# A change to a kernel

A Trainium2 kernel in raw Bass. Each change is traced through the code before it is run; then its result is given, and at the end why.

## The inputs

From the reference program:

~~~python
D_MODEL = 1024
BATCH = 1
SEQ = 256
DEPTH = 1
MOBA_HEAD_DIM = 64
MOBA_HEADS = (D_MODEL // 2) // MOBA_HEAD_DIM
MOBA_WIDTH = MOBA_HEADS * MOBA_HEAD_DIM
MOBA_BLOCK = 256
MOBA_TOPK = 3
Q_BLOCK = 128
GLA_HEADS = 4
GLA_VAL_DIM = (D_MODEL // 2) // GLA_HEADS
GLA_KEY_DIM = GLA_VAL_DIM // 2
GLA_VWIDTH = GLA_HEADS * GLA_VAL_DIM
GLA_KWIDTH = GLA_HEADS * GLA_KEY_DIM
GLA_GATE_RANK = 16
GLA_GATE_TAU = 16.0
GLA_CHUNK = 64
MIX_WIDTH = MOBA_WIDTH + GLA_VWIDTH
IN_COLS = 3 * MOBA_WIDTH + 2 * GLA_KWIDTH + 2 * GLA_VWIDTH + GLA_GATE_RANK
D_FF = 256 * ((8 * D_MODEL // 3 + 255) // 256)
CONV_WIDTH = 3
ROPE_THETA = 10000.0
EPS = 1e-6
MIX_WIDTH_2 = 256
CONV_K = 3
GMLP_GROUPS = 4
GMLP_CHUNK = 128
HEAD_DIM = 64
SB_HEADS = MIX_WIDTH_2 // HEAD_DIM
FOX_HEADS = MIX_WIDTH_2 // HEAD_DIM
N_BRANCH = 4
FFN_HIDDEN = -(-8 * D_MODEL // (3 * 256)) * 256
N_IN = sum(IN_SPLIT_SIZES)
_drawn_inputs = setup_inputs
def setup_inputs(seed=0):
    out = dict(first_inputs(seed))
    for name, value in second_inputs(seed + 1).items():
        if name != "x":
            out[name + "_2"] = value
    return out
def setup_inputs(seed=0):
    import zlib
    import numpy as np
    out = dict(_drawn_inputs(seed))
    spreads = {}
    factors = {'gla_norm_g': 4.744,
     'ffn_norm_g': 3.013,
     'conv_b': 3.082,
     'gmlp_ln_g_2': 5.066,
     'gmlp_ln_b_2': 22.05,
     'fox_q_norm_g_2': 7.994,
     'fox_k_norm_g_2': 8.0,
     'b_spatial_2': 2.783,
     'norm_ffn_g_2': 2.798}
    for name, (base, spread) in spreads.items():
        noise = np.random.default_rng([zlib.crc32(name.encode()), seed]).standard_normal(out[name].shape)
        drawn = base * np.exp(spread * noise) if base else spread * noise
        out[name] = __import__('jax').numpy.asarray(drawn.astype(out[name].dtype))
    for name, factor in factors.items():
        out[name] = (out[name] * factor).astype(out[name].dtype)
    return out
~~~

## The kernel

This version passes the check below. Parts that the changes do not touch are left out, as marked.

~~~python
from contextlib import ExitStack
import numpy as np
import concourse.bass as bass
from concourse import mybir
ALU = mybir.AluOpType
ACT = mybir.ActivationFunctionType
F32 = mybir.dt.float32
F32R = mybir.dt.float32r
AX_X = mybir.AxisListType.X
P = 128
T = 256
TT = T // P
# ... lines 13 to 16 left out
HD = 64
# ... lines 18 to 20 left out
GLA_H, GLA_K, GLA_V = 4, 64, 128
GLA_KW, GLA_VW, GATE_RANK, GATE_TAU = GLA_H * GLA_K, GLA_H * GLA_V, 16, 16.0
# ... lines 23 to 46 left out
GLA_LEVELS = [0, 128, 64, 32, 16, 8, 4, 2, 1]
LEVEL_SLAB = {n: max(2, i + 1) for i, n in enumerate(GLA_LEVELS)}
# ... lines 49 to 71 left out
def build(nc, x_in, slabs_in, vec_in, cst_in, out):
    with ExitStack() as ctx:
# ... lines 74 to 120 left out
        def s(name):
            if name not in S:
                S[name] = sem(name)
            return S[name]
# ... lines 125 to 128 left out
        class Chain:
# ... lines 130 to 133 left out
            def step(self, eng, ins):
                ins.then_inc(self.sem, 1)
                self.n += 1
                eng.wait_ge(self.sem, self.value())
# ... lines 138 to 150 left out
        def tenant(name, bank, gives_back=1):
            filled, freed = sum(n > 0 for n in tenants[bank]), sum(tenants[bank])
            tenants[bank].append(gives_back)
            lease[name] = (bank, filled + 1, freed, gives_back)
        def bank(name):
            return ps[:, lease[name][0], :]
        def full(name):
            return bank_full[lease[name][0]], lease[name][1]
        def fills(name):
            return bank_full[lease[name][0]], 1
        def frees(name):
            return bank_free[lease[name][0]], 1
        def given_back(name):
            b, _, before, gives_back = lease[name]
            return bank_free[b], before + gives_back
        def take_bank(pe, name):
            b, _, n, _ = lease[name]
            if n:
                pe.wait_ge(bank_free[b], n)
        for q in range(4):
            tenant(f"n0_{q}", 4 + q, 2)
        tenant("gg", 3)
        tenant("z", 2, 2)
# ... lines 174 to 180 stand in the diff
        tenant("go0", 4)
        tenant("go1", 3)
# ... lines 183 to 189 stand in the diff
        for q in range(4):
            tenant(f"w1_{q}", q, 0)
        for q in range(4):
            tenant(f"n1_{q}", 4 + q, 2)
        FREE = {"ffn1": 2, "ffn2": 1}
        ffn_lease = {}
        def ffn_tenants(k):
            for q in range(4):
                tenant(f"{k}_acc{q}", q, 0)
# ... lines 199 to 203 left out
        for q in range(4):
            tenant(f"n2_{q}", 4 + q, 2)
        for n, b in (("sq", 0), ("sk", 1), ("sv", 0), ("fq", 6), ("fk", 7), ("fv", 1), ("cc", 0), ("cx", 1), ("cb", 0),
                     ("u", 1), ("v", 0)):
            tenant(n, b, 2 if n in ("fq", "fk") else 1)
        for i, n in enumerate(EARLY):
            tenant(n, (i + 1) % 2)
        for hh in range(4):
            tenant(f"ss{hh}", 2 + hh % 2)
            tenant(f"sr{hh}", 5)
            if hh % 2 == 0:
                tenant(f"so{hh // 2}", 4)
        tenant("fqs", 2)
        tenant("fks", 3)
        tenant("f", 5)
        for hh in range(FOX_H):
# ... lines 220 to 280 left out
        qT, kT = piece(11520, 4, T), piece(12544, 4, T)
        mv = piece(13568, TT, 2, 256)
# ... lines 283 to 286 left out
        pt1 = [piece(3584 + 384 * j, 384) for j in range(2)]
# ... lines 288 to 292 left out
        zs, ea, Lt, wt = ([piece(at + 384 * j, 384) for j in range(2)] for at in (0, 768, 1536, 2304))
        fsq = [piece(3072 + 512 * j, 2, T) for j in range(2)]
        sgl = [piece(4096 + 1024 * j, 2, 512) for j in range(2)]
        sqT, skT = piece(7168, 2, T), piece(7680, 2, T)
        sv = piece(8192, TT, 256)
        fqp, fkp = piece(5632, FOX_H, T), piece(9216, FOX_H, T)
        fv = piece(10240, TT, 256)
# ... lines 300 to 305 left out
        pt2 = [piece(13568 + 384 * j, 384) for j in range(2)]
# ... lines 307 to 311 left out
        def merged(t, m):
            return t[:, :, :].rearrange("p k c -> p (k c)")[:, 512 * (m % 2):512 * (m % 2) + 512]
        levels_after = {k: [L for L in GLA_LEVELS if LEVEL_SLAB[L] == k] for k in range(2, 10)}
        def small_parts(dst):
            small = V("small").rearrange("p (k c) -> p k c", k=KT)
# ... lines 317 to 332 stand in the diff
        @block.sync
        def _(sp):
            for tt in range(TT):
                sp.dma_start(h[:, tt, :], x_in[tt * P:(tt + 1) * P, :]).then_inc(s(f"x{tt}_in"), 16)
                if tt == 0:
# ... lines 338 to 359 left out
        def _(pool):
            me = Chain("pool_step")
# ... lines 362 to 385 left out
            pool.wait_ge(*given_back("gk"))
            pool.wait_ge(s("gates_summed"), 1)
            for i, L in enumerate(GLA_LEVELS[1:]):
                if i >= 2:
                    pool.wait_ge(*full(f"lev{GLA_LEVELS[i - 1]}_1"))
# ... lines 391 to 395 left out
                pool.tensor_tensor(d[:, :, 0:L], mid, g[:, :, 0:L], ALU.subtract).then_inc(s("level_diff"), 1)
# ... lines 397 to 411 left out
        def _(act):
            me = Chain("act_step")
# ... lines 414 to 437 left out
            def norm_turned(n):
                for kt in range(KT):
                    act.wait_ge(*full(f"n{n}_{kt // 2}"))
                    act.activation(xhi[:, kt, :], bank(f"n{n}_{kt // 2}")[:, kt % 2 * T:(kt % 2 + 1) * T], ACT.Copy,
                                   scale=V(f"ng{n}")[:, kt:kt + 1]).then_inc(s("xhi_made"), 1)
            def evacuate(name, dst, func=ACT.Copy, scale=1.0):
                act.wait_ge(*full(name))
# ... lines 445 to 447 left out
                return act.activation(dst, src, func, scale=scale).then_inc(*frees(name))
# ... lines 449 to 459 left out
            act.wait_ge(*full("gg"))
            act.activation(ggT[0:GATE_RANK, :], bank("gg")[0:GATE_RANK, 0:T], ACT.Copy).then_inc(*frees("gg"))
            evacuate("gq", gqT, scale=SCALE)
            act.wait_ge(*full("z"))
            for c in range(2):
                act.activation(zb[:, c, :], bank("z")[:, c * T:(c + 1) * T], ACT.Identity,
                               bias=V("bgate")[:, c:c + 1]).then_inc(*frees("z"))
            act.wait_ge(*given_back("z"))
            me.step(act, act.activation(za, zb, ACT.Abs))
            me.step(act, act.activation(ze, za, ACT.Exp, scale=-1.0))
            act.activation(za, ze, ACT.Ln, bias=1.0).then_inc(s("z_ln"), 1)
# ... lines 471 to 473 left out
            def decay(i):
                act.wait_ge(s("level_diff"), i + 1)
                act.activation(Dl[i % 2], Dl[i % 2], ACT.Exp, scale=1.0 / GATE_TAU).then_inc(s("decay"), 1)
            def diag01():
                for par in range(2):
                    act.wait_ge(*full(f"lev128_{par}"))
                    act.activation(Acat[:, par::2, 1, :], bank(f"lev128_{par}")[:, 0:256].rearrange(
                        "p (a b) -> p a b", a=2), ACT.Copy).then_inc(*frees(f"lev128_{par}"))
            def softmax_head(hh, pre, pex):
                act.wait_ge(s("max_made"), hh + 1)
                c = 48 + 8 * (hh % 2)
                if hh >= 2:
                    act.wait_ge(*full(turned_name(hh - 2)))
                act.activation(pex[hh % 2][:, 0:128], bank(f"{pre}{hh % 8}")[:, 0:128], ACT.Exp, scale=SCALE,
                               bias=st[:, c:c + 1], accum_out=st[:, c + 2:c + 3]).then_inc(s("exp_made"), 1)
                act.activation(pex[hh % 2][:, 128:384], bank(f"{pre}{hh % 8}")[:, 128:384], ACT.Exp, scale=SCALE,
                               bias=st[:, c + 1:c + 2], accum_out=st[:, c + 3:c + 4])\
# ... lines 491 to 493 left out
            def turned_probs(hh, pt):
                name = turned_name(hh)
                act.wait_ge(*full(name))
                if hh % 8 >= 2:
                    act.wait_ge(*pv_done(hh - 2))
                act.activation(pt[hh % 2], bank(name)[:, 0:384], ACT.Copy).then_inc(*frees(name))
            def head_out(name, chunk):
                act.wait_ge(*full(name))
                act.activation(yhi[:, chunk, :], bank(name)[:, 0:T], ACT.Copy).then_inc(s("head_hi"), 1)
            def gla_norm(j):
                act.wait_ge(*full(f"gs{j}"))
                act.activation(orr[j], bank(f"gs{j}").rearrange("p (a b) -> p a b", a=2), ACT.Ln,
                               scale=1.0 / GLA_V, bias=eps).then_inc(*frees(f"gs{j}"))
                act.wait_ge(*given_back(f"gs{j}"))
                act.activation(orr[j], orr[j], ACT.Exp, scale=-0.5).then_inc(s("o_rstd"), 1)
# ... lines 509 to 517 left out
            for k in range(2, 12):
                name = IN1[k]
                if name in ROPED:
                    if ropes >= 2:
                        act.wait_ge(s("roped"), ropes - 1)
                    ropes += 1
                evacuate(name, DST[name])
                if k == 10:
                    for j in range(2):
                        act.wait_ge(*full(f"go{j}"))
# ... lines 528 to 545 left out
            act.wait_ge(*given_back("gr1"))
# ... lines 547 to 565 left out
            def ffn_step(k, f, i=None):
# ... lines 567 to 570 left out
                par = f % 2
                for j in range(2):
# ... lines 573 to 575 left out
                    if k == "ffn1":
                        for c in range(2):
# ... lines 578 to 583 left out
                            act.activation(yb[par][:, 2 * j + c, :], hidden(k, f, j)[:, c * T:(c + 1) * T],
                                           ACT.Identity, scale=sc, bias=bi).then_inc(s("tap2"), 1)
                    elif j == 0:
                        act.activation(sil[par], hidden(k, f, 0), ACT.Silu).then_inc(hidden_free(k, f, 0)[0], 1)
                if k == "ffn1":
                    act.wait_ge(*hidden_free(k, f, 0, i))
                    act.activation(sil[par], yb[par][:, 0:2, :].rearrange("p a b -> p (a b)"),
# ... lines 591 to 596 left out
                act.activation(yhi[:, 2 * par:2 * par + 2, :].rearrange("p a b -> p (a b)"), gt[par],
# ... lines 598 to 610 left out
            rnd(b2 + 1)
            norm_stats(2)
            norm_turned(2)
            rnd(b2 + 2)
            def y_hi(k, chunk, src, wait):
                act.wait_ge(*wait)
# ... lines 617 to 623 stand in the diff
                act.activation(ea[i % 2], wt[i % 2], ACT.Ln, bias=1.0).then_inc(s("stick_ln"), 1)
            def stick_b(i):
                act.wait_ge(*given_back(f"sr{i}"))
                act.activation(wt[i % 2], zs[i % 2], ACT.Exp).then_inc(s("stick_w"), 1)
            def fox_square(j):
                act.wait_ge(*full(("fq", "fk")[j]))
                act.activation(fsq[j], bank(("fq", "fk")[j]).rearrange("p (a b) -> p a b", a=2),
                               ACT.Square).then_inc(s("f_sq"), 1)
            def fox_norms():
                for j, n in enumerate(("fqs", "fks")):
                    act.wait_ge(*full(n))
                    act.activation(frs[j], bank(n).rearrange("p (a b) -> p a b", a=2), ACT.Ln,
                                   scale=1.0 / HD, bias=eps).then_inc(*frees(n))
                    act.wait_ge(*given_back(n))
                    act.activation(frs[j], frs[j], ACT.Exp, scale=-0.5).then_inc(s("f_rstd"), 1)
            def forget_gates():
                act.wait_ge(*full("f"))
                act.activation(fz, bank("f")[:, 0:T], ACT.Identity, bias=V("bf")).then_inc(*frees("f"))
                act.wait_ge(*given_back("f"))
                me.step(act, act.activation(lsa, fz, ACT.Abs))
                me.step(act, act.activation(lse, lsa, ACT.Exp, scale=-1.0))
                act.activation(lsa, lse, ACT.Ln, bias=1.0).then_inc(s("f_ln"), 1)
# ... lines 646 to 650 left out
            for k in range(19):
                if k >= 11:
                    early_gate(k - 11)
                elif IN2[k] in ("sq", "sk", "sv", "fv", "cc", "u", "v"):
                    evacuate(IN2[k], {"sq": sqT, "sk": skT, "sv": sv, "fv": fv, "cc": cc, "u": uT, "v": vt}[IN2[k]])
# ... lines 656 to 666 left out
                if k == 7:
                    act.wait_ge(*given_back("cx"))
                    for c in range(2):
                        act.activation(yv[:, c, :], xc[:, c, :], ACT.Copy,
                                       scale=V("wc2")[:, 4 + c:5 + c]).then_inc(s("yv_tap"), 1)
# ... lines 672 to 680 left out
                if k == 14:
                    act.wait_ge(*given_back("v"))
# ... lines 683 to 716 left out
        def _(dve):
            me = Chain("dve_step")
# ... lines 719 to 781 left out
            def level_scores(L):
                m = C(C_LEV + 128 * MASKED_LEVELS.index(L)).unsqueeze(1).broadcast_to([P, 4, P])
                for par in range(2):
                    dve.wait_ge(*full(f"lev{L}_{par}"))
                    src = bank(f"lev{L}_{par}").rearrange("p (a b) -> p a b", a=4)
                    if L == 0:
                        for blk in range(2):
                            ins = dve.tensor_tensor(Acat[:, par::2, 2 * blk, :], src[:, blk::2, :], m[:, 0:2, :],
                                                    ALU.mult)
                        ins.then_inc(*frees(f"lev{L}_{par}"))
                    else:
                        tmp = tmpm[par]
                        dve.tensor_tensor(tmp, src, m, ALU.mult).then_inc(*frees(f"lev{L}_{par}"))
                        dve.wait_ge(*given_back(f"lev{L}_{par}"))
                        for blk in range(2):
                            ins = dve.tensor_tensor(Acat[:, par::2, 2 * blk, :], Acat[:, par::2, 2 * blk, :],
                                                    tmp[:, blk::2, :], ALU.add)
                        ins.then_inc(s("scores_added"), 1)
                        dve.wait_ge(s("scores_added"), 2 * (MASKED_LEVELS.index(L) - 1) + par + 1)
            def rope(i, name, dst):
                dve.wait_ge(*given_back(name))
                me.step(dve, dve.tensor_tensor(dst, qpre[i % 2], C(C_COS, T).unsqueeze(1).broadcast_to([P, 2, T]), ALU.mult))
                dve.wait_ge(*full(name + "r"))
                dve.tensor_tensor(mrot, two(name + "r"), C(C_SIN, T).unsqueeze(1).broadcast_to([P, 2, T]),
                                  ALU.mult).then_inc(*frees(name + "r"))
                dve.wait_ge(*given_back(name + "r"))
                dve.tensor_tensor(dst, dst, mrot, ALU.add).then_inc(s("roped"), 1)
            def masked_max(hh, name):
                dve.wait_ge(*full(name))
# ... lines 811 to 818 left out
            def probs(hh, name, pex):
                c = 48 + 8 * (hh % 2)
                dve.wait_ge(s("exp_made"), hh + 1)
                dve.wait_ge(*given_back(name))
# ... lines 823 to 832 left out
            def gla_norm(j):
# ... lines 834 to 836 left out
                for c in range(2):
                    hh = 2 * j + c
                    ins = dve.scalar_tensor_tensor(out=orr[j][:, c, :], in0=orr[j][:, c, :],
# ... lines 840 to 880 left out
            def ffn_step(k, f, i=None):
# ... lines 882 to 885 left out
                par = f % 2
                for j in range(2):
                    for n in splits[j:j + 1] + (splits[2:] if j else []):
                        res(n, i)
                    if k == "ffn1":
                        for c in range(2):
# ... lines 892 to 895 left out
                            for tap in (1, 0):
# ... lines 897 to 901 left out
                                ins = dve.scalar_tensor_tensor(out=dst[:, o:], in0=src[:, 0:T - o], scalar=w,
# ... lines 903 to 912 left out
                else:
                    dve.wait_ge(*hidden_free(k, f, 0, i))
                    dve.wait_ge(*hidden_full(k, f, 1, i))
                    dve.tensor_tensor(gt[par], hidden(k, f, 1), sil[par], ALU.mult).then_inc(hidden_free(k, f, 1)[0], 1)
# ... lines 917 to 922 left out
            def ffn(k):
                ffn_step(k, 0)
                ffn_step(k, 1)
                with dve.Fori(0, FFN_PAIRS) as i:
                    me.loop(i, 8 if k == "ffn1" else 0)
                    ffn_step(k, 2, i)
                    ffn_step(k, 3, i)
                    me.end(FFN_PAIRS)
# ... lines 931 to 943 left out
            def stick_scores(i):
                dve.wait_ge(*full(f"ss{i}"))
                if i >= 2:
                    dve.wait_ge(s("stick_w"), i - 1)
                z = bank(f"ss{i}")
                dve.scalar_tensor_tensor(out=halves(zs[i % 2]), in0=halves(z[:, 0:384]), scalar=SCALE,
                                         in1=C(C_STN).unsqueeze(1).broadcast_to([P, 2, P]), op0=ALU.mult, op1=ALU.add)
                dve.tensor_scalar(zs[i % 2][:, 128:256], z[:, 128:256], SCALE, None, ALU.mult).then_inc(*frees(f"ss{i}"))
            def stick_soft(i):
                dve.wait_ge(s("stick_ln"), i + 1)
                dve.scalar_tensor_tensor(out=Lt[i % 2], in0=zs[i % 2], scalar=0.0, in1=ea[i % 2], op0=ALU.max,
                                         op1=ALU.add).then_inc(s("stick_soft"), 1)
            def stick_arg(i):
                dve.wait_ge(*full(f"sr{i}"))
                dve.tensor_tensor(zs[i % 2], zs[i % 2], bank(f"sr{i}")[:, 0:384], ALU.subtract)\
                   .then_inc(*frees(f"sr{i}"))
            def fox_normed(j):
                dve.wait_ge(s("f_rstd"), j + 1)
                dve.wait_ge(s("fox_filled"), 2)
                name, dst = ("fq", "fk")[j], (fqp, fkp)[j]
                for par in range(2):
                    r = slice(64 * par, 64 * par + 64)
                    dve.scalar_tensor_tensor(out=dst[r, par::2, :], in0=two(name)[r], scalar=V(name + "g")[r],
                                             in1=frs[j][r], op0=ALU.mult, op1=ALU.mult).then_inc(*frees(name))
            def forget_sums():
                dve.wait_ge(s("f_ln"), 1)
                me.step(dve, dve.scalar_tensor_tensor(out=lse, in0=fz, scalar=0.0, in1=lsa, op0=ALU.min,
                                                      op1=ALU.subtract))
                me.step(dve, dve.tensor_tensor_scan(lsa, onesT, lse, 0.0, ALU.mult, ALU.add))
                for par in range(2):
                    o = 64 * (1 - par)
                    for dst, at, scale in ((fqp, o, 1.0 / SCALE), (fkp, o + 32, -1.0 / SCALE)):
                        ins = dve.tensor_scalar(dst[at:at + 2, par::2, :],
                                                lsa[at:at + 2, :].unsqueeze(1).broadcast_to([2, 2, T]), scale, None,
# ... lines 978 to 997 left out
            def layer_norm():
                dve.wait_ge(s("v_rstd"), 1)
                for tt in range(TT):
                    ins = dve.scalar_tensor_tensor(out=vn[:, tt, :], in0=vn[:, tt, :], scalar=st[:, 30 + tt:31 + tt],
# ... lines 1002 to 1005 left out
            def spatial_gate():
                dve.wait_ge(*full("gm"))
# ... lines 1008 to 1010 left out
                for a in range(2):
                    ins = dve.tensor_tensor(yb4[:, a], gm[:, a], bsp[:, a, :].unsqueeze(1).broadcast_to([P, 2, P]),
                                            ALU.add)
                ins.then_inc(*frees("gm"))
                dve.wait_ge(*given_back("gm"))
                dve.tensor_tensor(vt, vt, uT, ALU.mult).then_inc(s("yb_made"), 1)
            dve.memset(onesT, 1.0)
            for k in range(19):
# ... lines 1019 to 1022 left out
                if k == 7:
                    dve.wait_ge(*given_back("cc"))
                    dve.wait_ge(*full("cx"))
                    dve.tensor_tensor(xc, two("cx"), cc, ALU.mult).then_inc(*frees("cx"))
                if k == 8:
                    conv_taps()
                    dve.wait_ge(*full("cb"))
# ... lines 1030 to 1058 left out
            for m in range(4):
                res_to(AT[("mix2", f"l3_{m}")] + 3)
                for n in range(N_BRANCH):
# ... lines 1062 to 1066 left out
                    else:
                        dve.wait_ge(*given_back(f"l{n}_{m}"))
                        gate = sgl[m % 2][:, n - 2, :]
                    dve.wait_ge(*full(f"br{m}_{n}"))
# ... lines 1071 to 1074 left out
                    if n:
                        dve.wait_ge(*given_back(f"br{m}_{n}"))
                        ins = dve.tensor_tensor(macc[m % 2], macc[m % 2], dst, ALU.add)
# ... lines 1078 to 1093 left out
        def _(pe):
# ... lines 1095 to 1097 left out
            def turn(n):
# ... lines 1099 to 1102 left out
                for tt in range(TT):
                    pe.wait_ge(s("diag_made"), 2 * n + tt + 1)
                    for kt in range(KT):
                        o = bank(f"n{n}_{kt // 2}")[:, kt % 2 * T + tt * P:kt % 2 * T + (tt + 1) * P]
                        mm = pe.matmul(o, src[:, tt, kt * P:(kt + 1) * P], diag[:, tt, :], start=True, stop=True)
                        if tt == TT - 1 and kt % 2:
                            mm.then_inc(*fills(f"n{n}_{kt // 2}"))
            def turned(n, kt):
                if n is not None and kt % 2 == 0:
                    pe.wait_ge(*given_back(f"n{n}_{kt // 2}"))
# ... lines 1113 to 1118 left out
            def feature_major(o, n, norm=None):
                hi, lo = slab_views(n, KT)
                for c in range(2):
                    for kt in range(KT):
                        turned(norm if c == 0 else None, kt)
                        cc_ = slice(c * P, (c + 1) * P)
                        mm = three(o[:, c * T:(c + 1) * T], hi[:, kt, cc_], lo[:, kt, cc_], xhi[:, kt, :],
                                   xlo[:, kt, :], kt == 0, kt == KT - 1)
                return mm
            def token_major(o, n):
                hi, lo = slab_views(n, KT)
                for tt in range(TT):
                    for kt in range(KT):
                        t_ = slice(tt * P, (tt + 1) * P)
                        mm = three(o[:, tt * 256:(tt + 1) * 256], xhi[:, kt, t_], xlo[:, kt, t_], hi[:, kt, :],
                                   lo[:, kt, :], kt == 0, kt == KT - 1)
                return mm
            def project(stage, name, how, norm=None):
# ... lines 1137 to 1140 left out
                ins.then_inc(*fills(name))
            def small_product(name, cols, norm=None):
                take_bank(pe, name)
                pe.wait_ge(s("small_lo"), 2)
                for kt in range(KT):
                    turned(norm, kt)
                    mm = three(bank(name)[:, 0:T], smh[:, kt, cols], sml[:, kt, cols], xhi[:, kt, :], xlo[:, kt, :],
                               kt == 0, kt == KT - 1)
                mm.then_inc(*fills(name))
            def out_slab(n, chunks, yh, yl, accs, first, last):
                hi, lo = slab_views(n, 2)
                for q in range(4):
                    tt, nh = q // 2, q % 2
                    for j in range(2):
                        mm = three(accs[q], yh[:, chunks[j], tt * P:(tt + 1) * P], yl[:, chunks[j], tt * P:(tt + 1) * P],
                                   hi[:, j, nh * 512:(nh + 1) * 512], lo[:, j, nh * 512:(nh + 1) * 512],
                                   first and j == 0, last and j == 1)
                    if last and q == 1:
                        mm.then_inc(s("first_tile_out"), 1)
# ... lines 1160 to 1168 left out
            pe.wait_ge(*given_back("gg"))
            for c in range(2):
                mm = pe.matmul(bank("z")[:, c * T:(c + 1) * T], V("wup")[0:GATE_RANK, c * P:(c + 1) * P],
                               ggT[0:GATE_RANK, :], start=True, stop=True)
            mm.then_inc(*fills("z"))
            project("in1", "gk", feature_major)
            def level(L):
                if L:
                    i = GLA_LEVELS.index(L) - 1
                    pe.wait_ge(s("level_scaled"), i + 1)
                    q_, k_ = Dl[i % 2], Kl[i % 2]
                else:
                    pe.wait_ge(*given_back("gq"))
                    pe.wait_ge(*given_back("gk"))
                    q_, k_ = gqT, gkT
                for par in range(2):
                    take_bank(pe, f"lev{L}_{par}")
                    o, r = bank(f"lev{L}_{par}"), slice(64 * par, 64 * par + 64)
                    for c in range(2):
                        if L == 128:
                            mm = pe.matmul(o[:, c * P:(c + 1) * P], k_[r, c, 0:P], q_[r, c, P:T], start=True, stop=True)
                        else:
                            for blk in range(2):
                                b = slice(blk * P, (blk + 1) * P)
                                mm = pe.matmul(o[:, (2 * c + blk) * P:(2 * c + blk + 1) * P], k_[r, c, b], q_[r, c, b],
                                               start=True, stop=True)
                    mm.then_inc(*fills(f"lev{L}_{par}"))
            def rotate(name):
                take_bank(pe, name + "r")
                pe.wait_ge(*given_back(name))
# ... lines 1199 to 1230 stand in the diff
                    take_bank(pe, name)
                cols = slice((hh % 2) * GLA_V, (hh % 2 + 1) * GLA_V)
                pe.matmul(bank(name)[:, o:o + T], gv[:, 0, hh // 2, cols],
                          Acat[:, hh, 0:2, :].rearrange("p a b -> p (a b)"), start=True, stop=False)
                mm = pe.matmul(bank(name)[:, o + P:o + T], gv[:, 1, hh // 2, cols], Acat[:, hh, 2, :], start=False,
                               stop=True)
                if hh % 2:
                    mm.then_inc(*fills(name))
            def gla_sums(j):
                take_bank(pe, f"gs{j}")
                pe.wait_ge(s("o_sq"), j + 1)
                pe.matmul(bank(f"gs{j}"), ones, osq[j].rearrange("p a b -> p (a b)"), start=True, stop=True)\
                  .then_inc(*fills(f"gs{j}"))
            for k in range(2, 12):
                name = IN1[k]
                project("in1", name, token_major if name[1] == "v" else feature_major)
                if k == 10:
                    pe.wait_ge(s("scores_added"), 2 * (len(MASKED_LEVELS) - 1))
                    pe.wait_ge(*given_back("lev128_1"))
                    pe.wait_ge(*given_back("gv1"))
                    for hh in range(GLA_H):
                        gla_values(hh)
                if k == 11:
                    for j in range(2):
# ... lines 1255 to 1272 stand in the diff
                if c == 0:
                    for q in range(4):
                        take_bank(pe, f"w1_{q}")
                if k < 2:
                    pe.wait_ge(*given_back(f"mo{2 * k + 1}"))
                else:
                    pe.wait_ge(s("gy_lo"), k - 1)
                pe.wait_ge(lo_made, s_ + 1)
                out_slab(s_, (2 * k, 2 * k + 1), yhi, ylo, [bank(f"w1_{q}") for q in range(4)], c == 0,
# ... lines 1282 to 1294 stand in the diff
            def ffn_up(k, f, i=None):
                norm = {"ffn1": 1, "ffn2": 3}[k]
                n = AT[(k, f"g{f}")]
                for j in range(2):
                    if i is not None or f >= 2 or ffn_lease[k][2 * (f % 2) + j][1]:
                        pe.wait_ge(*hidden_free(k, f, j, i, done=False))
                    pe.wait_ge(lo_made, n + j + 1 if i is None else n + j + 1 + 6 * i)
                    feature_major(hidden(k, f, j), n + j, norm if (f, j) == (0, 0) else None).then_inc(hidden_full(k, f, j)[0], 1)
            def ffn_down(k, f, i=None):
                n = AT[(k, f"d{f}")]
                if f == 0:
                    for q in range(4):
                        take_bank(pe, f"{k}_acc{q}")
                pe.wait_ge(s(f"g_lo_{k}"), f + 1 if i is None else f + 1 + 2 * i)
                pe.wait_ge(lo_made, n + 1 if i is None else n + 1 + 6 * i)
                par = f % 2
                out_slab(n, (2 * par, 2 * par + 1), yhi, ylo, [bank(f"{k}_acc{q}") for q in range(4)], f == 0,
                         f == FF - 1)\
                    .then_inc(down_used[k], 1)
            def ffn(k):
# ... lines 1315 to 1320 left out
                        ffn_down(k, f - 1, i)
                ffn_up(k, FF - 3)
                ffn_down(k, FF - 4)
                ffn_up(k, FF - 2)
                ffn_up(k, FF - 1)
                for f in range(FF - 3, FF):
# ... lines 1327 to 1339 stand in the diff
                pe.wait_ge(s("stick_soft"), i + 1)
# ... lines 1341 to 1350 stand in the diff
                pe.wait_ge(*given_back("fk"))
                pe.wait_ge(s("forget_made"), 1)
                o = bank(name)
# ... lines 1354 to 1363 stand in the diff
                pe.wait_ge(s("f_sq"), j + 1)
                pe.matmul(bank(name), C(C_HEAD), fsq[j].rearrange("p a b -> p (a b)"), start=True, stop=True)\
                  .then_inc(*fills(name))
            def spatial_gate():
                take_bank(pe, "gm")
                pe.wait_ge(s("v_normed"), 1)
                wsp = V("wsp").rearrange("p (a b) -> p a b", a=4)
                for g in range(4):
                    r = slice(64 * (g % 2), 64 * (g % 2) + 64)
                    for c in range(2):
                        at = (g // 2) * T + c * P
                        mm = pe.matmul(bank("gm")[r, at:at + P], vn[:, c, g * 64:(g + 1) * 64], wsp[:, g, :],
                                       start=True, stop=True)
                mm.then_inc(*fills("gm"))
            for k, name in enumerate(IN2 + EARLY):
                how = token_major if name in ("sv", "fv", "v") else feature_major
                project("in2", name, how, 2 if k == 0 else None)
# ... lines 1381 to 1402 stand in the diff
                n = AT[("mix2", f"o{m}")]
                if m == 0:
                    for q in range(4):
                        take_bank(pe, f"w2_{q}")
                pe.wait_ge(s("merged_lo"), m + 1)
# ... lines 1408 to 1411 left out
            for m in range(4):
# ... lines 1413 to 1416 left out
                if m == 0:
                    pe.wait_ge(s("y_lo"), 2)
                    pe.wait_ge(*given_back("so1"))
                    pe.wait_ge(*given_back("fo1"))
                hi, lo = [t[:, n_ % SPLIT, :].rearrange("p (n k c) -> p n k c", n=4, k=2) for t in (hiw, low)]
                for n in range(N_BRANCH):
                    take_bank(pe, f"br{m}_{n}")
                    for c in range(2):
                        for k in range(2):
                            c_ = slice(c * P, (c + 1) * P)
                            mm = three(bank(f"br{m}_{n}")[:, c * T:(c + 1) * T], hi[:, n, k, c_], lo[:, n, k, c_],
                                       yhi[:, 2 * n + k, :], ylo[:, 2 * n + k, :], k == 0, k == 1)
                    mm.then_inc(*fills(f"br{m}_{n}"))
# ... lines 1430 to 1450 left out
    for n, L in enumerate(MASKED_LEVELS):
# ... lines 1452 to 1543 left out
~~~

## The check

Each version is built for the chip and then run in the instruction-level simulator with its race detector on. The run must end, and the outputs must be finite and agree with the reference within bounds. A version can fail by a data race, a semaphore race, a deadlock, NaN or inf, wrong values, a read of memory that it has not written, or a refusal by the build. The simulator fills memory that was never written with NaN and refuses most reads of bytes that still belong to an earlier tile. The race detector takes semaphore waits and drains, with what follows from them, as order. Queue order serves between TensorE's matmuls and transposes, except in the row-tile case below; on another engine it does not order a compute instruction's write after an earlier compute instruction's read, whatever the distance. It also counts as data races, when nothing orders them, two engines on one PSUM bank and 32-partition quadrant, reads included; two matmuls from different row tiles of one tiling mode into one bank and quadrant; and two Pool instructions in which different Q7 cores both read or both write the same 16 partitions, the cores being counted from each operand's start partition. A wait on an engine's compute instruction covers its earlier compute instructions. Most reads of SBUF or PSUM bytes last written under another tensor's name are refused, padding included.

## Change 1, to the kernel above

~~~diff
--- before.py
+++ after.py
@@ -174,7 +174,7 @@
         for i, n in enumerate(IN1):
             tenant(n, i % 2)
         for n in ("mq0", "mk0", "mq1", "mk1"):
-            tenant(n + "r", 2)
+            tenant(n + "r", 7)
         for L in GLA_LEVELS:
             for par in range(2):
                 tenant(f"lev{L}_{par}", 3 + par)
@@ -183,7 +183,7 @@
         for j in range(2):
             tenant(f"gs{j}", 4 - j)
         for hh in range(MOBA_H):
-            tenant(f"ms{hh}", 5)
+            tenant(f"ms{hh}", 2 if hh % 2 else 5)
             tenant(f"mt{hh}", 6)
             if hh % 2 == 0:
                 tenant(f"mo{hh // 2}", 7)
@@ -317,16 +317,8 @@
             return [(dst[:, :, 0:GATE_RANK], small[:, :, 0:GATE_RANK]),
                     (dst[:, :, GATE_RANK:].rearrange("p k (a b) -> p k a b", a=4)[:, :, :, 0:2],
                      small[:, :, GATE_RANK:].rearrange("p k (a b) -> p k a b", a=4))]
-        def pv_signal(hh):
-            name = f"mo{hh // 2}" if hh < 8 else f"fo{(hh - 8) // 2}"
-            return fills(name) if hh % 2 else (s("pv_first"), 1)
         def pv_done(hh):
-            name = f"mo{hh // 2}" if hh < 8 else f"fo{(hh - 8) // 2}"
-            return full(name) if hh % 2 else (s("pv_first"), hh // 2 + 1)
-        def stick_signal(i):
-            return fills(f"so{i // 2}") if i % 2 else (s("stick_first"), 1)
-        def stick_done(i):
-            return full(f"so{i // 2}") if i % 2 else (s("stick_first"), i // 2 + 1)
+            return full(f"mo{hh // 2}" if hh < 8 else f"fo{(hh - 8) // 2}")
         def halves(ap):
             return ap.rearrange("p (a b) -> p a b", b=128)[:, 0:3:2, :]
         block = ctx.enter_context(nc.Block())
@@ -617,7 +609,7 @@
                 act.activation(yhi[:, chunk:chunk + 2, :], src, ACT.Copy).then_inc(s(f"y_hi{k}"), 1)
             def stick_a(i):
                 if i >= 2:
-                    act.wait_ge(*stick_done(i - 2))
+                    act.wait_ge(*full(f"so{(i - 2) // 2}"))
                 act.wait_ge(*given_back(f"ss{i}"))
                 me.step(act, act.activation(ea[i % 2], zs[i % 2], ACT.Abs))
                 me.step(act, act.activation(wt[i % 2], ea[i % 2], ACT.Exp, scale=-1.0))
@@ -1199,32 +1191,34 @@
                 pe.matmul(bank(name + "r"), C(C_ROT), qpre[ROPED.index(name) % 2].rearrange("p a b -> p (a b)"), start=True, stop=True)\
                   .then_inc(*fills(name + "r"))
             pe.wait_ge(s("cst_rest_in"), 16)
-            def softmax_scores(i, name):
-                take_bank(pe, name)
-                o = bank(name)
-                r, c = slice(64 * (i % 2), 64 * (i % 2) + 64), i // 2
-                pe.wait_ge(s("roped"), 2 if i < 4 else 4)
-                pe.matmul(o[:, 0:P], qT[r, c, 0:P], kT[r, c, 0:P], start=True, stop=True)
-                pe.matmul(o[:, P:3 * P], qT[r, c, P:T], kT[r, c, :], start=True, stop=True).then_inc(*fills(name))
+            def softmax_scores(p):
+                pair = [(bank(f"ms{i}"), slice(64 * (i % 2), 64 * (i % 2) + 64)) for i in (2 * p, 2 * p + 1)]
+                for i in (2 * p, 2 * p + 1):
+                    take_bank(pe, f"ms{i}")
+                pe.wait_ge(s("roped"), 2 if p < 2 else 4)
+                for o, r in pair:
+                    pe.matmul(o[:, 0:P], qT[r, p, 0:P], kT[r, p, 0:P], start=True, stop=True)
+                for i, (o, r) in enumerate(pair):
+                    pe.matmul(o[:, P:3 * P], qT[r, p, P:T], kT[r, p, :], start=True, stop=True)\
+                      .then_inc(*fills(f"ms{2 * p + i}"))
             def turn_probs(hh, name, pex):
                 take_bank(pe, name)
                 pe.wait_ge(s("probs_made"), hh + 1)
                 for j in range(3):
                     mm = pe.transpose(bank(name)[:, j * P:(j + 1) * P], pex[hh % 2][:, j * P:(j + 1) * P], ident)
                 mm.then_inc(*fills(name))
-            def values(i, hh, turned, name, pt, v0, v1, ready, signal=None):
-                if i % 2 == 0:
-                    take_bank(pe, name)
-                pe.wait_ge(*ready)
-                r = slice(64 * (i % 2), 64 * (i % 2) + 64)
-                pe.matmul(bank(name)[r, 0:T], v0, pt[:, 0:T], start=True, stop=False)
-                mm = pe.matmul(bank(name)[r, P:T], v1, pt[:, T:T + P], start=False, stop=True)
-                return mm
-            def moba_values(i):
-                cols = slice((i % 4) * HD, (i % 4 + 1) * HD)
-                mm = values(i, i, f"mt{i}", f"mo{i // 2}", pt1[i % 2], mv[:, 0, i // 4, cols], mv[:, 1, i // 4, cols],
-                            given_back(f"mt{i}"))
-                return mm
+            def values(name, heads):
+                take_bank(pe, name)
+                for par, (pt, v0, v1) in enumerate(heads):
+                    pe.matmul(bank(name)[64 * par:64 * par + 64, 0:T], v0, pt[:, 0:T], start=True, stop=False)
+                for par, (pt, v0, v1) in enumerate(heads):
+                    mm = pe.matmul(bank(name)[64 * par:64 * par + 64, P:T], v1, pt[:, T:T + P], start=False, stop=True)
+                mm.then_inc(*fills(name))
+            def moba_values(p):
+                for i in (2 * p, 2 * p + 1):
+                    pe.wait_ge(*given_back(f"mt{i}"))
+                cols = [slice((i % 4) * HD, (i % 4 + 1) * HD) for i in (2 * p, 2 * p + 1)]
+                values(f"mo{p}", [(pt1[j], mv[:, 0, p // 2, cols[j]], mv[:, 1, p // 2, cols[j]]) for j in range(2)])
             def gla_values(hh):
                 name, o = f"go{hh // 2}", hh % 2 * T
                 if hh % 2 == 0:
@@ -1255,18 +1249,15 @@
                         gla_sums(j)
                 if IN1[k - 1] in ROPED:
                     rotate(IN1[k - 1])
-                if k >= 5:
-                    softmax_scores(k - 5, f"ms{k - 5}")
+                if k >= 5 and k % 2:
+                    softmax_scores((k - 5) // 2)
+                for L in levels_after.get(k, []):
+                    level(L)
                 if k >= 6:
                     turn_probs(k - 6, f"mt{k - 6}", pex1)
-                if k >= 7:
-                    if k == 7:
-                        pe.wait_ge(*given_back("mv0"))
-                    if k == 11:
-                        pe.wait_ge(*given_back("mv1"))
-                    moba_values(k - 7).then_inc(*pv_signal(k - 7))
-                for L in levels_after.get(k, []):
-                    level(L)
+                if k in (8, 10):
+                    pe.wait_ge(*given_back("mv0"))
+                    moba_values((k - 8) // 2)
             def out_1(c):
                 n = OUT1[c]
                 k, s_ = int(n[1:]), AT[("out1", n)]
@@ -1282,13 +1273,12 @@
                          c == len(OUT1) - 1)\
                     .then_inc(proj_used["out1"], 1)
             out_1(0)
-            softmax_scores(7, "ms7")
             turn_probs(6, "mt6", pex1)
-            moba_values(5).then_inc(*pv_signal(5))
+            pe.wait_ge(*given_back("mv1"))
+            moba_values(2)
             out_1(1)
             turn_probs(7, "mt7", pex1)
-            moba_values(6).then_inc(*pv_signal(6))
-            moba_values(7).then_inc(*pv_signal(7))
+            moba_values(3)
             out_1(2)
             out_1(3)
             turn(1)
@@ -1327,13 +1317,16 @@
                     ffn_down(k, f)
             ffn("ffn1")
             turn(2)
-            def stick_scores(i):
-                name = f"ss{i}"
-                take_bank(pe, name)
+            def stick_scores(p):
+                pair = [(bank(f"ss{i}"), slice(64 * (i % 2), 64 * (i % 2) + 64)) for i in (2 * p, 2 * p + 1)]
+                for i in (2 * p, 2 * p + 1):
+                    take_bank(pe, f"ss{i}")
                 pe.wait_ge(*given_back("sk"))
-                o, r, c = bank(name), slice(64 * (i % 2), 64 * (i % 2) + 64), i // 2
-                pe.matmul(o[:, 0:T], skT[r, c, 0:P], sqT[r, c, :], start=True, stop=True)
-                pe.matmul(o[:, T:T + P], skT[r, c, P:T], sqT[r, c, P:T], start=True, stop=True).then_inc(*fills(name))
+                for o, r in pair:
+                    pe.matmul(o[:, 0:T], skT[r, p, 0:P], sqT[r, p, :], start=True, stop=True)
+                for i, (o, r) in enumerate(pair):
+                    pe.matmul(o[:, T:T + P], skT[r, p, P:T], sqT[r, p, P:T], start=True, stop=True)\
+                      .then_inc(*fills(f"ss{2 * p + i}"))
             def stick_sums(i):
                 name = f"sr{i}"
                 take_bank(pe, name)
@@ -1341,10 +1334,10 @@
                 pe.matmul(bank(name)[:, 0:3 * P], C(C_SUF), Lt[i % 2], start=True, stop=False)
                 pe.matmul(bank(name)[:, P:2 * P], ones, Lt[i % 2][:, 2 * P:3 * P], start=False, stop=True)\
                   .then_inc(*fills(name))
-            def stick_values(i):
-                cols = slice(i * HD, (i + 1) * HD)
-                mm = values(i, i, None, f"so{i // 2}", wt[i % 2], sv[:, 0, cols], sv[:, 1, cols], (s("stick_w"), i + 1))
-                return mm
+            def stick_values(p):
+                pe.wait_ge(s("stick_w"), 2 * p + 2)
+                cols = [slice(i * HD, (i + 1) * HD) for i in (2 * p, 2 * p + 1)]
+                values(f"so{p}", [(wt[j], sv[:, 0, cols[j]], sv[:, 1, cols[j]]) for j in range(2)])
             def fox_scores(i):
                 name = f"fs{i}"
                 take_bank(pe, name)
@@ -1354,10 +1347,11 @@
                 pe.matmul(o[:, 0:P], fqp[:, i, 0:P], fkp[:, i, 0:P], start=True, stop=True)
                 mm = pe.matmul(o[:, P:3 * P], fqp[:, i, P:T], fkp[:, i, :], start=True, stop=True)
                 mm.then_inc(*fills(name))
-            def fox_values(i):
-                cols = slice(i * HD, (i + 1) * HD)
-                return values(i, 8 + i, None, f"fo{i // 2}", pt2[i % 2], fv[:, 0, cols], fv[:, 1, cols],
-                              given_back(f"ft{i}"))
+            def fox_values(p):
+                for i in (2 * p, 2 * p + 1):
+                    pe.wait_ge(*given_back(f"ft{i}"))
+                cols = [slice(i * HD, (i + 1) * HD) for i in (2 * p, 2 * p + 1)]
+                values(f"fo{p}", [(pt2[j], fv[:, 0, cols[j]], fv[:, 1, cols[j]]) for j in range(2)])
             def fox_norm(j):
                 name = ("fqs", "fks")[j]
                 take_bank(pe, name)
@@ -1381,22 +1375,22 @@
                 if k == 6:
                     for j in range(2):
                         fox_norm(j)
-                if 2 <= k <= 5:
-                    stick_scores(k - 2)
+                if k in (2, 4):
+                    stick_scores((k - 2) // 2)
                 if 3 <= k <= 6:
                     stick_sums(k - 3)
-                if 4 <= k <= 7:
+                if k in (5, 7):
                     pe.wait_ge(*given_back("sv"))
-                    stick_values(k - 4).then_inc(*stick_signal(k - 4))
+                    stick_values((k - 5) // 2)
                 if k == 7:
                     small_product("f", slice(16, 144))
                 if 9 <= k <= 12:
                     fox_scores(k - 9)
                 if 10 <= k <= 13:
                     turn_probs(8 + k - 10, f"ft{k - 10}", pex2)
-                if 11 <= k <= 14:
+                if k in (12, 14):
                     pe.wait_ge(*given_back("fv"))
-                    fox_values(k - 11).then_inc(*pv_signal(8 + k - 11))
+                    fox_values((k - 12) // 2)
                 if k == 17:
                     spatial_gate()
             def mix_out(m):
~~~

### Trace

1. Hunks in order:
- Leases: `mq0r`..`mk1r` move from bank 2 to bank 7. Odd `ms` heads move from bank 5 to bank 2.
- `pv_signal`, `stick_signal` and `stick_done` go. `pv_done(hh)` becomes `full("mo..")` or `full("fo..")` of the pair.
- `stick_a(i)` waits on `so{(i-2)//2}`.
- `softmax_scores(p)`, `values(name, heads)` and `moba_values(p)` work on pairs.
- Slab loop: scores come at odd k from 5 and levels come before `turn_probs`. `moba_values` is at k = 8 and 10.
- Tail: `softmax_scores(7)` goes. Pair 2 follows `turn_probs(6)` and pair 3 follows `turn_probs(7)`.
- `stick_scores(p)` is at k = 2, 4 and `stick_values(p)` at 5, 7. `fox_values(p)` is at 12, 14.

2. Row tiles in the scores. For p=0 the matmuls read rows 0-63 into `ms0` (bank 5) and rows 64-127 into `ms1` (bank 2). The issue order is bank 5, 2, 5, 2. Two row tiles in flight would collide only in one bank and quadrant, and here the banks differ. In `stick_scores`, `ss{hh}` is bank `2 + hh % 2`, so head 0 has bank 2 and head 1 has bank 3. This closes by the bank numbers.

3. Start flags in scores. All four score matmuls use `start=True` on disjoint columns and none accumulates afterwards. A later clear of bits in the same bank leaves the data alone.

4. `values`: can the interleaving lose a partial sum? Head 0 starts on partitions 0-63 and head 1 starts on 64-127 of the same bank. Then both add to columns 128-255. The Trainium skill's PSUM page says `first_mm` clears bits over the bank times the quadrants written. Head 1's start therefore clears quadrants 2 and 3 only, and head 0's bits in 0 and 1 survive. All four have K=128, so only column tiles differ, which may share a bank on disjoint partitions.

5. One increment on the last of the four. Does it cover head 0's last matmul? The TensorE page states that MATMULs complete in program order and that a single increment on the last tile is sound. The check also lets a wait cover earlier instructions of the engine.

6. Score leases, bank 5: `ms0, ms2, ms4, ms6`. Bank 2: `z` (gives back 2), `ms1, ms3, ms5, ms7`, then `w1_2`.
- k=5: `ms0` needs bank 5's earlier holders, and `ms1` needs `bank_free[2]` at 2 after `z`, which was consumed long before.
- k=7: `ms2, ms3` need `ms0, ms1` freed. Before, `ms2` at k=7 needed `ms1` freed too, through the shared bank.
- k=9 and k=11 need `ms3` and `ms5` freed, again the old demand.
The loop thus adds no later demand here.

7. Bank 7: `n0_3`, four rotations, `mo0`..`mo3`, `n1_3`. Is `mk1r` used before `mo0` at k=8? Score heads 4 and 5 at k=9 wait `roped` 4, so `mk1` is rotated by k=9. Only an `IN1` index of 8 would put it after `mo0` and lock the lease. `rotate(IN1[k - 1])` stands ahead of the values in an iteration, so index 7 suffices. `IN1` is left out.

8. Pair values for the softmax branch. At k=8 `turn_probs(2)` needs `mt1` freed and `moba_values(0)` needs `mt0` and `mt1` given back. ScalarE's `turned_probs(0)` and `(1)` have no wait on values. `turned_probs(2)` waits for `mo0`, filled at k=8 without `mt2`. `turned_probs(3)` passes on the same count. At k=10 pair 1 needs `mt2`, `mt3` and a freed `mo0`. `mo0` was also filled at k=8 before, and its successor is now taken one slab later. `turned_probs(4)` waits `mo1`, filled at k=10. No cycle shows.

9. WAR on `pt1`: `turned_probs(3)` overwrites `pt1[1]`, read by head 1. `full("mo0")` is raised by the last matmul of the pair and covers that read. The same holds for `pt2` with `fo0`.

10. Tail: `out_1(0)` takes `w1_2` in bank 2 and so now waits for `ms7` freed. `ms7` is filled at k=11. Its release needs `softmax_head(7)`, which waits `max_made` 8 and full `mt5` (k=11). If ScalarE ran `turned_probs(6)` ahead of it, `mt6` would sit behind `out_1(0)` and the engines would lock. The order on ScalarE lies in lines left out. Then pair 2 waits `mt4` and `mt5`; `turned_probs(6)` waits `mo2`, filled after `turn_probs(6)`. Pair 3 waits `mt6` and `mt7`. Both follow properly.

11. Operands: `mv[:, 0, p // 2, cols[j]]` gives for p=1 heads 2, 3 in group 0, and for p=3 heads 6, 7 in group 1, with cols `(i % 4) * HD`. This equals the old `i // 4`. The wait for `mv0` precedes pairs 0 and 1, and `mv1` precedes pair 2 and covers pair 3. `qT[r, p]` equals the old `c = i // 2`. `skT`, `sqT`, `sv` and `fv` map likewise.

12. Levels before `turn_probs`: at k=6 level 8 needs `level_scaled` 5 and freed lev banks. Does its producer wait for `mt0`? `decay` waits only `level_diff`, but it shares ScalarE's queue with `turned_probs(0)`. A `decay` placed behind that would lock. The placement is left out; Pool's visible waits in the level loop concern earlier `lev` fills only.

13. Stick branch: `stick_values(0)` at k=5 waits `stick_w` 2, so it needs `stick_b(1)`. `stick_a(2)` waits `full("so0")`. Hence ScalarE must issue `stick_b(1)` before `stick_a(2)`. Formerly `stick_first` needed only `stick_b(0)`. `sr1` is produced at k=4 after `stick_soft` 2, so `stick_b(1)` can run without slab 5's values. If the order is b(1), a(2), then `so0` is filled at k=5 and `stick_a(2)` goes on. The calls lie in omitted lines, so neither order can be claimed.

14. Stick scores at k=4 need `ss0` and `ss1` freed by VectorE's `stick_scores(0)` and `(1)`, which wait on no values. `stick_scores(2)` waits `stick_w` 1 and `(3)` waits 2, before overwriting `zs`. These counts are unchanged. `wt[0]` is read by the pair and rewritten by `stick_a(2)` only after `full("so0")`.

15. Fox: k=12 waits `ft0` and `ft1`; `turned_probs(10)` waits `fo0`, filled at k=12. `fo1` is filled at k=14, as before. The mix waits on `given_back("so1")` and `("fo1")` still match leases, because each pair raises one fill as it did. The removed semaphores have no user left in the printed code.

16. Weighing: data, flags, banks and counts hold on the printed lines. No race or wrong index appears. What remains is deadlock through ScalarE's unseen order, first `decay` against `turned_probs`, then `ms7` before `out_1(0)`, then `stick_b(1)` against `stick_a(2)`. `IN1`'s order matters as well. None is shown to fail. The riskiest new access is the interleaved accumulation of two heads in one bank, closed by the 64-partition slices of `bank(name)[64 * par:64 * par + 64, ...]`. A pass is the more likely forecast, with a hang as the alternative.

Verdict before the run: it passes the check (chance of passing: 60 in 100).

### Result

The version deadlocked.

~~~text
DeadlockException: Deadlock detected!
simulate(): machine quiescent with 20 timeline(s) still parked — deadlock:
  Core 0: DVE waits for ACT, ACT waits for PE, PE waits for DVE.
  The program has branches, so an instruction said to be still to come may never run.
  Core 0: DVE is stuck at I-1924 (TensorScalarPtr, kernel.py:946): stick_ln (Sem165) is 2 and must be >= 3. ACT I-796 (Activation, kernel.py:616) would add 1
~~~

## Trying a fix

The message has DVE in `stick_soft(2)`, short of `stick_ln` 3; ACT's `Ln` of `stick_a(2)` would add it. `stick_a(2)` now waits `full("so0")`. PE fills `so0` in `stick_values(0)` at k=5, behind `stick_sums(2)`, which waits `stick_soft` 3, DVE's missing signal. That closes DVE, ACT, PE. The new wait in `stick_a` set it off; formerly `stick_first` rose at k=4. A repair can let `stick_ln` 3 come without `so0`, yet it must protect `wt[0]` until the pair has read it. Moving only the PE call would still need `stick_b(1)` before `stick_a(2)` in unprinted lines. Keeping the intermediate in `ea` and moving the wait to `stick_b` needs neither. Fox has no such loop: `turn_probs(10)` never needs `fo0`.

~~~diff
--- before.py
+++ after.py
@@ -609,11 +609,11 @@
                 act.activation(yhi[:, chunk:chunk + 2, :], src, ACT.Copy).then_inc(s(f"y_hi{k}"), 1)
             def stick_a(i):
+                act.wait_ge(*given_back(f"ss{i}"))
+                me.step(act, act.activation(ea[i % 2], zs[i % 2], ACT.Abs))
+                me.step(act, act.activation(ea[i % 2], ea[i % 2], ACT.Exp, scale=-1.0))
+                act.activation(ea[i % 2], ea[i % 2], ACT.Ln, bias=1.0).then_inc(s("stick_ln"), 1)
+            def stick_b(i):
                 if i >= 2:
                     act.wait_ge(*full(f"so{(i - 2) // 2}"))
-                act.wait_ge(*given_back(f"ss{i}"))
-                me.step(act, act.activation(ea[i % 2], zs[i % 2], ACT.Abs))
-                me.step(act, act.activation(wt[i % 2], ea[i % 2], ACT.Exp, scale=-1.0))
-                act.activation(ea[i % 2], wt[i % 2], ACT.Ln, bias=1.0).then_inc(s("stick_ln"), 1)
-            def stick_b(i):
                 act.wait_ge(*given_back(f"sr{i}"))
                 act.activation(wt[i % 2], zs[i % 2], ACT.Exp).then_inc(s("stick_w"), 1)
~~~

`stick_a(2)` needs only `ss2` given back, so `stick_sums(2)` can run. `stick_values(0)` then needs `stick_b(1)`, which precedes `stick_b(2)` and its new wait. `ea[0]` stays safe: `ss2` given back follows `stick_w` 1, hence `sr0` and `stick_soft(0)`; the same chain covers `Lt[0]`. In-place activations stand elsewhere. The remaining risk is a later deadlock in the fox part or an unseen call order, so a pass is likely. Chance of passing: 86 in 100.

The patched version passed the check.

The run confirms that the loop is gone and that the race detector accepts `ea` rewritten in place; the patched version was not run on a chip. The patch cures the fault, keeps every pairing and gives up none of the change. The `so0` wait now stands ahead of the overwrite of `wt` in `stick_b`, and no longer ahead of the same head's `stick_ln`. The forecast's "`stick_b(1)`, which precedes `stick_b(2)`" rests on call order in left-out lines. `stick_values(0)` ahead of `stick_sums(2)` is another possible place.

## Why change 1 failed

The deciding rule comes from the code: a wait blocks everything behind it on its engine, so a signal issued further down a queue cannot release a wait that stands ahead of it there. Before the change, head 0's values had a signal of their own, issued at k = 4, ahead of `stick_sums(2)` at k = 5, so the wait in `stick_a(2)` did not depend on those sums. A chip would hang too, since these waits can never be met.

The trace in hindsight. Step 13 went wrong. It says "If the order is b(1), a(2), then `so0` is filled at k=5 and `stick_a(2)` goes on." That looked at ScalarE's order and at `stick_w`, and assumed that TensorE reaches `stick_values(0)` at k = 5. The printed loop has `if 3 <= k <= 6:` with `stick_sums(k - 3)` above `if k in (5, 7):`. The lock holds even with the favourable order, so no omitted line was needed to find it.

Step 16's "None is shown to fail" falls with it. Its third suspicion had the right ScalarE wait but the wrong partner.

The other suspicions (`decay` behind `turned_probs`, `ms7` before `out_1(0)`, the order of `IN1`) are not faults: the patched version leaves those places alone and passes. Step 8 recounts correctly that the softmax pair has no such cycle, because `turn_probs(2)` waits for nothing that `mo0` holds back.

To carry over. When a change pairs two heads' work and so delays a completion that another engine waits for, list every wait now ahead of it on its own queue, in the same iteration too, and follow each back to see whether it needs the waiter.
